# A change to a kernel

A Trainium2 kernel in Tile. Each change is traced through the code before it is run; then its result is given, and at the end why.

## The inputs

From the reference program:

~~~python
D_MODEL = 2048
BATCH = 1
SEQ = 512
DEPTH = 2
N_MIXERS = 2
N_FOX = (DEPTH + 1) // 2
N_RWKV = DEPTH // 2
FOX_HEAD_DIM = 64
FOX_HEADS = D_MODEL // FOX_HEAD_DIM
Q_BLOCK = 128
RWKV_HEAD_DIM = 64
RWKV_HEADS = D_MODEL // RWKV_HEAD_DIM
DECAY_LORA = max(32, int(round(1.8 * math.sqrt(D_MODEL) / 32)) * 32)
ICLR_LORA = max(32, int(round(1.8 * math.sqrt(D_MODEL) / 32)) * 32)
VRES_LORA = max(32, int(round(1.3 * math.sqrt(D_MODEL) / 32)) * 32)
N_SHIFT_MIX = 6
NORM_EPS = 1e-6
LNX_EPS = 64e-5
kernel_name = "fox_rwkv7_interleaved_adaln_trunk"
_drawn_inputs = setup_inputs
def setup_inputs(seed: int = 0) -> dict:
    key = jax.random.key(seed)
    ks = iter(jax.random.split(key, 40))
    D, H = D_MODEL, FOX_HEADS
    def nrm(shape, scale):
        return jax.random.normal(next(ks), shape, jnp.float32) * scale
    def uni(shape, lo, hi):
        return jax.random.uniform(next(ks), shape, jnp.float32, minval=lo, maxval=hi)
    return {
        "x": nrm((BATCH, SEQ, D), 1.0),
        "c": nrm((BATCH, D), 1.0),
        "norm_w": 1.0 + nrm((DEPTH, D), 0.02),
        "w_mod": nrm((DEPTH, D, 3 * D), D ** -0.5),
        "b_mod": nrm((DEPTH, 3 * D), 0.02),
        "fox_w_in": nrm((N_FOX, D, 4 * D + H), D ** -0.5),
        "fox_b_f": uni((N_FOX, H), 1.0, 4.0),
        "fox_q_norm_w": 1.0 + nrm((N_FOX, FOX_HEAD_DIM), 0.02),
        "fox_k_norm_w": 1.0 + nrm((N_FOX, FOX_HEAD_DIM), 0.02),
        "fox_w_out": nrm((N_FOX, D, D), D ** -0.5),
        "rwkv_mu": uni((N_RWKV, N_SHIFT_MIX, D), 0.0, 1.0),
        "rwkv_w_in": nrm((N_RWKV, 4, D, D), D ** -0.5),
        "rwkv_w0": uni((N_RWKV, D), -6.0, -1.0),
        "rwkv_w1": nrm((N_RWKV, D, DECAY_LORA), D ** -0.5),
        "rwkv_w2": nrm((N_RWKV, DECAY_LORA, D), 0.5 * DECAY_LORA ** -0.5),
        "rwkv_a0": nrm((N_RWKV, D), 0.1),
        "rwkv_a1": nrm((N_RWKV, D, ICLR_LORA), D ** -0.5),
        "rwkv_a2": nrm((N_RWKV, ICLR_LORA, D), 0.5 * ICLR_LORA ** -0.5),
        "rwkv_v0": nrm((N_RWKV, D), 0.1),
        "rwkv_v1": nrm((N_RWKV, D, VRES_LORA), D ** -0.5),
        "rwkv_v2": nrm((N_RWKV, VRES_LORA, D), 0.5 * VRES_LORA ** -0.5),
        "rwkv_k_k": 0.85 + nrm((N_RWKV, D), 0.02),
        "rwkv_k_a": 1.0 + nrm((N_RWKV, D), 0.02),
        "rwkv_r_k": nrm((N_RWKV, RWKV_HEADS, RWKV_HEAD_DIM), 0.1),
        "rwkv_lnx_w": 1.0 + nrm((N_RWKV, D), 0.02),
        "rwkv_lnx_b": nrm((N_RWKV, D), 0.02),
        "rwkv_w_out": nrm((N_RWKV, D, D), D ** -0.5),
    }
def setup_inputs(seed=0):
    import zlib
    import numpy as np
    out = dict(_drawn_inputs(seed))
    spreads = {}
    factors = {'norm_w': 3.114,
     'fox_q_norm_w': 8.0,
     'fox_k_norm_w': 8.0,
     'rwkv_a0': 3.169,
     'rwkv_v0': 2.924,
     'rwkv_lnx_w': 40.631,
     'rwkv_lnx_b': 39.123,
     'rwkv_k_k': 4.902,
     'rwkv_k_a': 2.676}
    for name, (base, spread) in spreads.items():
        noise = np.random.default_rng([zlib.crc32(name.encode()), seed]).standard_normal(out[name].shape)
        drawn = base * np.exp(spread * noise) if base else spread * noise
        out[name] = __import__('jax').numpy.asarray(drawn.astype(out[name].dtype))
    for name, factor in factors.items():
        out[name] = (out[name] * factor).astype(out[name].dtype)
    return out
~~~

## The kernel

This version passes the check below. Parts that the changes do not touch are left out, as marked.

~~~python
from contextlib import ExitStack, contextmanager
from heapq import heappop, heappush
import numpy as np
import concourse.bass as bass
import concourse.tile as tile
from concourse import mybir
from concourse.masks import make_identity
F = mybir.dt.float32
R = mybir.dt.float32r
AF = mybir.ActivationFunctionType
OP = mybir.AluOpType
AX = mybir.AxisListType
PSUM = bass.MemoryType.PSUM
DRAM = bass.MemoryType.DRAM
P = 128
T = 512
D = 2048
KT = D // P
WK = 4
H = 32
DH = 64
C = 64
NCH = T // C
NJ, UC = 4, 2
NG, NU = KT // NJ, NCH // UC
LW, LA_, LV = 96, 96, 64
NS0 = 32 + 5 * P
NS1 = 6 * P
NL = LW + LA_ + LV
EDEC = float(np.exp(-0.5))
LN2 = float(np.log(2.0))
V_NW, V_BM, V_MU = 0, 2, 8
V_W0, V_A0, V_V0, V_KK, V_KA, V_RK, V_LW, V_LB = 14, 15, 16, 17, 18, 19, 20, 21
V_C = 22
NV = 23
def wtiles(w):
    n = w.shape[1] // P
    return np.ascontiguousarray(w.reshape(KT, P, n, P).transpose(2, 1, 0, 3))
def lay(x, c, norm_w, w_mod, b_mod, fox_w_in, fox_b_f, fox_q_norm_w, fox_k_norm_w,
# ... lines 40 to 63 left out
    o["qkw"] = ac(np.stack([np.tile(fox_q_norm_w[0], 2), np.tile(fox_k_norm_w[0], 2)], 1))
    o["bf"] = ac(fox_b_f.T)
    return {k: ac(v, dtype=np.float32) for k, v in o.items()}
class InOrder:
    def __init__(self, tc, engine):
        self.tc, self.engine, self.on, self.last, self.clock = tc, engine, False, None, None
    def __getattr__(self, name):
        f = getattr(self.engine, name)
        def issue(*a, **k):
            with ExitStack() as s:
                if self.on and self.last is not None:
                    s.enter_context(self.tc.issue_after(self.last.ins))
                self.last = f(*a, **k)
            if self.clock and name in ("matmul", "transpose"):
                o, n = a[0], 1
                for d in o.shape[1:]:
                    n *= d
                w = o.shape[0] if a[1].shape[0] > 64 else o.shape[0] * a[1].shape[0] / P
                self.clock.t += (1 if a[2].dtype == R else 4) * n * w / P / 2400
            return self.last
        return issue
    @contextmanager
    def behind(self):
        on, self.on = self.on, True
        yield
        self.on = on
class Flow:
    def __init__(self):
        self.t, self.n, self.heap = 0, 0, []
    def start(self, at, task):
        self.n += 1
        heappush(self.heap, (at, self.n, task))
    def run(self):
        while self.heap and self.heap[0][0] <= self.t:
            at, _, task = heappop(self.heap)
            d = next(task, None)
            if d is not None:
                self.start(max(at, self.t - 0.8) + d, task)
    def drain(self):
        while self.heap:
            self.t = max(self.t, self.heap[0][0])
            self.run()
def body(ctx, tc, a, out, dbg=None, stop=0):
# ... lines 107 to 110 left out
    cp = ctx.enter_context(tc.tile_pool(name="cp", bufs=1))
    wp = ctx.enter_context(tc.tile_pool(name="wp", bufs=4))
# ... lines 113 to 115 left out
    def act_pool(name, bufs):
        ast.close()
        cur["a"] = ast.enter_context(tc.tile_pool(name=name, bufs=bufs, side="right",
                                                   reuse_waits="tile"))
    pst = ExitStack()
    ctx.callback(pst.close)
    def psum(name, **tags):
        pst.close()
        cur["p"] = pst.enter_context(tc.tile_pool(name=name, bufs=1, space=PSUM,
                                                  reuse_waits="tile"))
        cur["t"] = tags
        assert sum(tags.values()) <= 8
    dr = ctx.enter_context(tc.tile_pool(name="dr", bufs=1, space=DRAM))
    def bank(tag, bufs=None):
        return cur["p"].tile([P, T], F, tag=tag, bufs=cur["t"][tag], name=tag)
    vecs = cp.tile([P, NV, KT], F, name="vecs")
    sp.dma_start(vecs, a["vecs"])
    qkw = cp.tile([P, 2], F, name="qkw")
    bf = cp.tile([32, 1], F, name="bf")
    ident = cp.tile([P, P], F, name="ident")
    make_identity(nc, ident)
    blk = cp.tile([P, P], F, name="blk")
# ... lines 138 to 140 left out
    onesD = cp.tile([P, P], F, name="onesD")
    pool.memset(onesD, 1.0 / D)
    eps = cp.tile([P, 1], F, name="eps")
    pool.memset(eps, 1e-6)
    one = cp.tile([P, 1], F, name="one")
# ... lines 146 to 148 left out
    qwn = cp.tile([P, 1], F, name="qwn")
    pool.tensor_scalar(qwn, qkw[:, 0:1], DH ** -0.5, None, op0=OP.mult)
    bsc = cp.tile([P, 2, KT], F, name="bsc")
    for l in range(2):
        pool.tensor_scalar(bsc[:, l, :], vecs[:, V_BM + 3 * l + 1, :], 1.0, None, op0=OP.add)
    mraw = cp.tile([P, 4, 2 * KT], F, name="mraw")
    shift = cp.tile([P, 2, KT], F, name="shift")
    scale = cp.tile([P, 2, KT], F, name="scale")
    gate = cp.tile([P, 2, KT], F, name="gate")
    lneps = cp.tile([P, 1], F, name="lneps")
    pool.memset(lneps, 64e-5)
    nfloor = cp.tile([P, 1], F, name="nfloor")
    pool.memset(nfloor, -2.0 ** 26 * 1e-24 / DH)
    floor = cp.tile([P, 1], F, name="floor")
    pool.memset(floor, 2.0 ** 26 * 1e-24 / DH)
    oka = cp.tile([P, KT], F, name="oka")
    pool.tensor_scalar(oka, vecs[:, V_KA, :], -1.0, 1.0, op0=OP.mult, op1=OP.add)
    omu = cp.tile([P, 3, KT], F, name="omu")
# ... lines 167 to 169 left out
    lnb = cp.tile([P, 1], F, name="lnb")
    pool.memset(lnb, 10.0 * LN2)
    center = cp.tile([P, P], F, name="center")
    pool.tensor_tensor(out=center, in0=ident, in1=blk, op=OP.subtract)
    blkr = cp.tile([P, P], R, name="blkr")
    centerr = cp.tile([P, P], R, name="centerr")
    vfT = dr.tile([KT, P, T], F, name="vfT")
    x1d = dr.tile([KT, P, T], F, name="x1d")
    qrow = dr.tile([4, H, T], F, name="qrow")
    krow = dr.tile([4, H, T], F, name="krow")
    h1d = dr.tile([KT, P, T + 1], F, name="h1d")
    atd = dr.tile([NG, P, NU, NJ, UC * C], F, name="atd")
    bkd = dr.tile([NG, P, NU, 2, NJ, UC * C], F, name="bkd")
    qtd = dr.tile([KT, P, NCH, C], F, name="qtd")
    mld = dr.tile([4, P, 32, 32], F, name="mld")
    qld = dr.tile([4, P, 32, 32], F, name="qld")
    kTd = dr.tile([KT, P, T], F, name="kTd")
    ipd = dr.tile([NG, P, NU, NJ, UC * C], F, name="ipd")
    aad = dr.tile([KT, P, T], F, name="aad")
    svd = dr.tile([KT, P, T], F, name="svd")
    rTd = dr.tile([NG, P, NU, NJ, UC * C], F, name="rTd")
    vvd = dr.tile([NG, P, NU, NJ, UC * C], F, name="vvd")
    vtd = dr.tile([NG, T, 2, NJ, DH], F, name="vtd")
    ypd = dr.tile([NG, P, NU, NJ, UC * C], F, name="ypd")
    gd = dr.tile([KT, P, T], F, name="gd")
    mxd = dr.tile([3, KT, P, T], F, name="mxd")
    ogd = dr.tile([KT, P, T], F, name="ogd")
    zrd = dr.tile([KT, P, T], F, name="zrd")
    def act_hi(hi, src):
        act.activation(hi, src, AF.Copy)
    def split(hi, lo, src):
        act_hi(hi, src)
        dve.tensor_tensor(out=lo, in0=src, in1=hi, op=OP.subtract)
    def new_act(k):
        hi = cur["a"].tile([P, T], R, tag="hi", name="hi")
        lo = cur["a"].tile([P, T], R, tag="lo", name="lo")
        return hi, lo
    def wload(src, nk, m, tag="", pool_=None, bufs=None):
        q = pool_ or wp
        raw = q.tile([P, nk, m], F, tag="raw" + tag, name="raw", bufs=bufs or (3 if q is wp else None))
        sp.dma_start(raw, src)
        hi = q.tile([P, nk, m], R, tag="whi" + tag, name="whi", bufs=bufs)
        lo = q.tile([P, nk, m], R, tag="wlo" + tag, name="wlo", bufs=bufs)
        split(hi, lo, raw)
        return hi, lo
    def mm3(o, w, k, x, first, last, m0=0, m1=P):
        wh, wl = w
        xh, xl = x
        pe.matmul(o, wh[:, k, m0:m1], xh, start=first, stop=False)
        pe.matmul(o, wl[:, k, m0:m1], xh, start=False, stop=False)
        pe.matmul(o, wh[:, k, m0:m1], xl, start=False, stop=last)
    def proj(src, A):
        o = bank("pj")
        for h in range(0, KT, WK):
            w = wload(src[:, h:h + WK, :], WK, P)
            for k in range(WK):
                mm3(o, w, k, A[h + k], h + k == 0, h + k == KT - 1)
        return o
    mdone = set()
    def mod_unit(mp, cb, l, part, t):
        for h in range(2):
            s = slice(h * D // 2, (h + 1) * D // 2)
            w = mp.tile([P, D // 2], F, tag="wm", name="wm", bufs=3)
# ... lines 233 to 246 left out
    def silu_c(mp):
        cb = mp.tile([P, D], F, name="cb", bufs=1)
        cs = mp.tile([P, KT], F, name="cs", bufs=1)
        i = act.activation(cs, vecs[:, V_C], AF.Silu)
        return cb, cs, i
    def table(name, after):
        with tc.issue_after(after.ins):
            i = act.preload_act_table_set(name)
        return tc.issue_after(i.ins)
    def rstd_of(q, src, e, ev, tag, refine=True, bufs=None):
        r = q.tile([P, T], F, tag=tag, name=tag, bufs=bufs)
        act.activation(r, src, AF.Ln, bias=e)
        act.activation(r, r, AF.Exp, scale=-0.5)
        if refine:
            u = q.tile([P, T], F, tag=tag + "u", name=tag + "u", bufs=1)
            dve.scalar_tensor_tensor(out=u, in0=src, scalar=ev, in1=r, op0=OP.add, op1=OP.mult)
            dve.scalar_tensor_tensor(out=u, in0=u, scalar=-0.5, in1=r, op0=OP.mult, op1=OP.mult)
            dve.scalar_tensor_tensor(out=r, in0=u, scalar=1.5, in1=r, op0=OP.add, op1=OP.mult)
        return r
    def load(q, src, tag, shape=(P, T), bufs=None):
        t = q.tile(list(shape), F, tag=tag, name=tag, bufs=bufs)
        sp.dma_start(t, src)
        return t
    freed, spent = set(), set()
    PLEAD = 4
    def backbone(fl, tiles, at, ready, ends, pairs=(), lead=6, pre=()):
# ... lines 273 to 287 left out
        def fetch(n):
            i, h = parts[n]
            raw = wp.tile([P, WK, P], F, tag="raw", name="raw", bufs=3)
# ... lines 291 to 294 left out
            hi = wp.tile([P, WK, P], R, tag="whi", name="whi")
            lo = wp.tile([P, WK, P], R, tag="wlo", name="wlo")
# ... lines 297 to 300 left out
        def ending(task, i):
            yield from task
            freed.add(i)
# ... lines 304 to 335 left out
    NZ = 9
    A = []
    act_pool("ap0", 16)
    psum("ps0", pj=2, ss=1, S=2, tr=2, pv=1)
    with ExitStack() as s0:
        lq = s0.enter_context(tc.tile_pool(name="lq", bufs=2, reuse_waits="tile"))
# ... lines 342 to 344 left out
        zq = zst.enter_context(tc.tile_pool(name="zs", bufs=1, side="right", reuse_waits="tile"))
        cbp = cst.enter_context(tc.tile_pool(name="cb", bufs=1, side="right", reuse_waits="tile"))
        zs = [zq.tile([P, T], F, name=f"zs{i}") for i in range(NZ)]
        with tc.tile_pool(name="st0", bufs=2, reuse_waits="tile") as q:
# ... lines 349 to 351 left out
            def xload(k):
                x = q.tile([P, T], F, tag=f"r{k}", name=f"x{k}", bufs=1)
                sp.dma_start(x, a["xT"][k])
                xs.append(x)
            def wm_load(n, parts=1):
                if n >= 2 * KT:
                    return
                w = q.tile([P, D], F, tag="wm", name="wm", bufs=3)
                m = D // parts
                for i in range(parts):
                    sp.dma_start(w[:, i * m:(i + 1) * m],
                                 a["wmodT"][0, (1 - n % 2) * KT + n // 2][:, i * m:(i + 1) * m])
                wms.append(w)
            def mod0(n, parts=1):
                if n >= 2 * KT:
                    return
                k, part, w, m = n // 2, 1 - n % 2, wms[n], D // parts
                acc = (bsc[:, 0, k:k + 1] if part else vecs[:, V_BM, k:k + 1])
                for i in range(parts):
                    s = slice(i * m, (i + 1) * m)
                    o = (scale if part else shift)[:, 0, k:k + 1] if i == parts - 1 else \
                        mraw[:, part, i:i + 1]
                    dve.tensor_tensor_reduce(out=w[:, s], in0=w[:, s], in1=cb[:, s], scale=1.0,
                                             scalar=acc, op0=OP.mult, op1=OP.add, accum_out=o)
                    acc = o
            rws, ws = {}, {}
            def w_load(k):
                if k < KT:
                    rws[k] = q.tile([P, 1, NS0], F, tag="raws", name="raw")
                    sp.dma_start(rws[k], a["wst0"][k:k + 1].rearrange("k p n -> p k n"))
            def w_hi(k):
                if k < KT:
                    hi = q.tile([P, 1, NS0], R, tag="whis", name="whi")
                    act_hi(hi, rws[k])
                    ws[k] = hi, q.tile([P, 1, NS0], R, tag="wlos", name="wlo")
            def operand(k):
                if k >= KT:
                    return
                xn = q.tile([P, T], F, tag="xn", name="xn")
# ... lines 391 to 403 left out
            def z_load(n):
                if n < len(zt):
                    j, g = zt[n]
                    zraw[n] = wp.tile([P, WK, P], F, tag="raw", name="raw", bufs=3)
                    sp.dma_start(zraw[n], a["wz"][j][:, g * WK:g * WK + WK, :])
            def z_split(n):
                if n < len(zt):
                    hi = wp.tile([P, WK, P], R, tag="whi", name="whi")
                    lo = wp.tile([P, WK, P], R, tag="wlo", name="wlo")
                    split(hi, lo, zraw.pop(n))
                    zw[n] = hi, lo
            def z_unit(n, i):
                j, g = zt[n]
                if i == 0:
                    zo[n] = bank("pj")
                mm3(zo[n], zw[n], i, A[g * WK + i], i == 0, i == WK - 1)
                if i == WK - 1:
                    zend.append(n)
            def zadds():
                while zend:
                    n = zend.pop(0)
                    j, g = zt[n]
                    if g == 0:
                        act.activation(zs[j], zo.pop(n), AF.Copy)
                    else:
                        dve.tensor_tensor(out=zs[j], in0=zs[j], in1=zo.pop(n), op=OP.add)
# ... lines 430 to 448 left out
            for k in range(KT):
                sq = q.tile([P, T], F, tag=("sq", "xn")[k % 2], name="sq")
# ... lines 451 to 462 left out
            rstd = q.tile([P, T], F, tag="rs0", name="rs0", bufs=1)
# ... lines 464 to 468 left out
            u = q.tile([P, T], F, tag="sq", name="rs0u")
# ... lines 470 to 524 left out
        fl = Flow()
# ... lines 526 to 530 left out
        q = sq0.enter_context(tc.tile_pool(name="at", bufs=2, reuse_waits="tile"))
        cmask = q.tile([P, T], F, name="cmask", bufs=1)
# ... lines 533 to 535 left out
        def until(i):
            while i is not None and i not in ends:
                yield 0.2
        def norm(j, i, o, e):
# ... lines 540 to 543 left out
            sq = q.tile([P, T], F, tag="sq", name="sq", bufs=1)
            act.activation(sq, o, AF.Square)
            yield 0.6
            h = q.tile([P, T], R, tag="sqh", name="h", bufs=1)
            l = q.tile([P, T], R, tag="sql", name="l", bufs=1)
# ... lines 549 to 556 left out
            r = q.tile([P, T], F, tag="rs", name="rs", bufs=1)
# ... lines 558 to 560 left out
            u = q.tile([P, T], F, tag="sq", name="rsu", bufs=1)
# ... lines 562 to 565 left out
            t = q.tile([P, T], F, tag="t", name="t")
# ... lines 567 to 572 left out
        HS = (slice(0, 64), slice(64, 128))
        OFF = [0, 1, 3, 6]
        def gates(fp):
            u, e, lf = (q.tile([P, T], F, tag="Sm", name=n, bufs=3)[0:32] for n in "uel")
# ... lines 577 to 584 left out
            on, cum = (q.tile([P, T], F, tag=f"pT{i}0", name="on", bufs=1)[0:32]
# ... lines 586 to 590 left out
            for i, (sg, row, r0) in enumerate(((1.0, qrow, 2), (-1.0, krow, 0))):
                hr = q.tile([P, T], R, tag=f"k1{i}", name="cr", bufs=1)[0:32]
                pr = q.tile([P, 10 * P], F, tag="pr", name="cs")
# ... lines 594 to 604 left out
        def score(qk, pr, i):
# ... lines 606 to 608 left out
            S = bank("S")
# ... lines 610 to 612 left out
            Sm = q.tile([P, T], F, tag="Sm", name="Sm", bufs=3)
            mx = q.tile([P, 3], F, tag="mx", name="mx", bufs=6)
# ... lines 615 to 622 left out
            rc = q.tile([P, 1], F, tag="rc", name="rc", bufs=4)
            dve.reciprocal(rc, mx[:, 2:3])
            pool.tensor_scalar(pi, pi, rc, 1.0, op0=OP.mult, op1=OP.mult)
        def pair(j):
# ... lines 627 to 629 left out
            qs, ks = (q.tile([68, 2, T], R, tag=n + "2", name=n + "2", bufs=1) for n in "qk")
# ... lines 631 to 633 left out
            for h in range(2):
                s, t = HS[h], HS[1 - h]
                q1, k1 = (q.tile([P, T], R, tag=f"{n}1{h}", name=n + "1", bufs=1)
# ... lines 637 to 652 left out
            for h in range(2):
                prs.append(q.tile([P, 10 * P], F, tag="pr", name="pr"))
# ... lines 655 to 662 left out
            for h in range(2):
                ts = []
                for b in range(4):
# ... lines 666 to 671 left out
                    t = q.tile([P, m], F, tag=f"pT{h}{b}", name="pT", bufs=1)
# ... lines 673 to 687 left out
            t = lq.tile([P, T], F, tag="og", name="og")
# ... lines 689 to 692 left out
        def values(j, o, e):
            yield from until(e)
            vT = q.tile([P, T], F, tag="vT", name="vT", bufs=1)
# ... lines 696 to 702 left out
            v = q.tile([P, 4, P], F, tag="vt", name="vt", bufs=3)
# ... lines 704 to 706 left out
        def first():
            t = lq.tile([P, T], F, tag="z", name="k0")
            act.activation(t, st[2], AF.Copy)
            fl.start(fl.t, norm(0, 0, st[1], None))
            yield 4
            fl.start(fl.t, norm(0, 1, t, None))
            fl.start(fl.t + 4, gates(st[0]))
            yield 4
            fl.start(fl.t, norm(1, 0, st[4], None))
            fl.start(fl.t + 6, values(0, st[3], None))
            yield 3
            fl.start(fl.t, norm(1, 1, st[5], None))
        def zfin(j, o, e):
            yield from until(e)
            z = q.tile([P, T], F, tag="zt", name="zt", bufs=2)
            act.activation(z, o, AF.Copy)
            yield 0.6
            pool.tensor_tensor(out=zs[j], in0=zs[j], in1=z, op=OP.add)
            yield 1.5
            sp.dma_start(zrd[j], zs[j])
        def mods(us):
            for u in us:
                fl.start(fl.t, mod_unit(q, cb, *u))
                yield MOD
        def zed(j, o, e):
            z = lq.tile([P, T], F, tag="z", name="z")
# ... lines 733 to 764 left out
        def gatings():
# ... lines 766 to 771 left out
            xp.append(s0.enter_context(tc.tile_pool(name="x1", bufs=1)))
            gz.append(gst.enter_context(tc.tile_pool(name="gz", bufs=1, reuse_waits="tile")))
# ... lines 774 to 778 left out
        def halve(k, g):
            G.append(new_act(k))
            act_hi(G[k][0], g)
            yield 0.6
            dve.tensor_tensor(out=G[k][1], in0=g, in1=G[k][0], op=OP.subtract)
            ready.add((id(G), k))
        def gathering():
            for k in range(KT - 2):
                while k not in gdone or (id(A), k) not in spent:
                    yield 0.1
                fl.start(fl.t, halve(k, gs[k]))
                yield 0.3
        def output(j, o, e):
            xr = load(lq, a["xT"][j], "z")
            yield from until(e)
            x = xp[0].tile([P, T], F, name=f"x1{j}")
# ... lines 795 to 798 left out
            if j == 0:
                act.preload_act_table_set("natural_log_exp_and_others")
                acc.append(xp[0].tile([P, T], F, name="acc"))
                act.activation(acc[0], x, AF.Square)
            else:
                sq = lq.tile([P, T], F, tag="og", name="sq")
# ... lines 805 to 811 left out
        free = {"g0": 4}
# ... lines 813 to 820 left out
        fl.start(70, mods([(0, 2, t) for t in range(KT)] + [(1, 1, t) for t in range(KT)] +
                         [(1, 0, t) for t in range(KT)] + [(1, 2, t) for t in range(KT)]))
        fl.start(0, gatings())
        tiles = [(a["wz"][j], A, zfin, j, KT - WK) for j in range(NZ)]
# ... lines 825 to 831 left out
        at = {}
# ... lines 833 to 839 left out
        ss = bank("ss")
# ... lines 841 to 848 left out
        A = []
        ks = [bank(t) for t in ("pj", "pj", "x", "x", "S", "S")]
        with tc.tile_pool(name="st1", bufs=2, reuse_waits="tile") as q:
            rws, ws, xns, hps, gms, mks = ({} for _ in range(6))
            def w_load(k):
                if k < KT:
                    rws[k] = q.tile([P, 1, NS1], F, tag="raws", name="raw", bufs=3)
                    sp.dma_start(rws[k], a["wst1"][k:k + 1].rearrange("k p n -> p k n"))
            def w_hi(k):
                if k < KT:
                    hi = q.tile([P, 1, NS1], R, tag="whis", name="whi", bufs=3)
                    act_hi(hi, rws[k])
                    ws[k] = hi, q.tile([P, 1, NS1], R, tag="wlos", name="wlo", bufs=3)
            def hidden(k):
                if k >= KT:
                    return
                xn = q.tile([P, T], F, tag="xn", name="xn")
                dve.scalar_tensor_tensor(out=xn, in0=x1[k], scalar=scale[:, 1, k:k + 1],
                                         in1=rstd1, op0=OP.mult, op1=OP.mult)
                xns[k] = xn
            def shifted(k):
                if k >= KT:
                    return
                xn = xns.pop(k)
                hp = hps[k] = q.tile([P, T + 1], F, tag="hp", name="hp", bufs=5)
                pool.memset(hp[:, 0:1], 0.0)
                act.activation(hp[:, 1:], xn, AF.Identity, bias=shift[:, 1, k:k + 1])
                sp.dma_start(h1d[k], hp)
                g = gms[k] = q.tile([P, T], F, tag="g", name="g", bufs=4)
                act.activation(g, hp[:, 1:], AF.Copy, scale=omu[:, 0, k:k + 1])
            def mix(k):
                if k >= KT:
                    return
                m = mks[k] = q.tile([P, T], F, tag="m", name="m")
                dve.scalar_tensor_tensor(out=m, in0=hps[k][:, 0:T],
                                         scalar=vecs[:, V_MU + 2, k:k + 1], in1=gms.pop(k),
                                         op0=OP.mult, op1=OP.add)
                A.append(new_act(k))
                act_hi(A[k][0], m)
            def mixr(k):
                if k >= KT:
                    return
                m = q.tile([P, T], F, tag="mr", name="mr")
                hp = hps.pop(k)
                act.activation(m, hp[:, 1:], AF.Copy, scale=omu[:, 1, k:k + 1])
                dve.scalar_tensor_tensor(out=m, in0=hp[:, 0:T], scalar=vecs[:, V_MU, k:k + 1],
                                         in1=m, op0=OP.mult, op1=OP.add)
                sp.dma_start(mxd[1, k], m)
            def w_lo(k):
                if k < KT:
                    dve.tensor_tensor(out=ws[k][1], in0=rws.pop(k), in1=ws[k][0],
                                      op=OP.subtract)
            def low(k):
                if k < KT:
                    dve.tensor_tensor(out=A[k][1], in0=mks.pop(k), in1=A[k][0],
                                      op=OP.subtract)
# ... lines 905 to 919 left out
            for k in range(KT):
# ... lines 921 to 929 left out
                for i, o in enumerate(ks):
                    mm3(o, w, 0, A[k], k == 0, k == KT - 1, i * P, (i + 1) * P)
    def col(v, j):
        return vecs[:, v, j:j + 1]
    def c3(t):
        return t.rearrange("p (c t) -> p c t", c=NCH)
    def u3(t):
        return t.rearrange("p (u t) -> p u t", u=NU)
    def of(d, j):
        return d[j // NJ][:, :, j % NJ]
    fl = Flow()
    NK = KT - len(ks)
    mq = ctx.enter_context(tc.tile_pool(name="mq", bufs=2, reuse_waits="tile"))
    vst = ExitStack()
    ctx.callback(vst.close)
    vq = vst.enter_context(tc.tile_pool(name="vq", bufs=2, reuse_waits="tile"))
    pools = ExitStack()
    ctx.callback(pools.close)
    q = pools.enter_context(tc.tile_pool(name="kq", bufs=2, reuse_waits="tile"))
# ... lines 949 to 953 left out
    def until(i):
        while i not in ends:
            yield 0.2
    NHP = 5
    free = {"m": NHP, "eI": 1, "eN": 1, "bk": 1, "B": 1, "gab": 12, "qt": 5, "chunk": 4, "prk": 2, "bv": 2, "z": 2, "sv": 1, "vf": 2}
    rings = {"S": {}, "x": {}}
    def need(tag):
        r = rings[tag]
        while len(r) > 1 and r[len(r) - 2] > fl.t:
            yield 0.2
        r[len(r)] = 1e9
        return len(r) - 1
    def need2(tag):
        r = rings[tag]
        while any(r[i] > fl.t for i in range(max(0, len(r) - 2), len(r))):
            yield 0.1
        n = len(r)
        r[n] = r[n + 1] = 1e9
        return n, n + 1
    def read(tag, n):
        rings[tag][n] = fl.t + 0.7
    def means(q, w, x, th, tl):
        hi = q.tile([P, T], R, tag=th, name="mhi")
        lo = q.tile([P, T], R, tag=tl, name="mlo")
        act_hi(hi, x)
        yield 0.6
        dve.tensor_tensor(out=lo, in0=x, in1=hi, op=OP.subtract)
        yield 1.8
        n = yield from need("S")
        ss = bank("S")
        pe.matmul(ss, w, hi, start=True, stop=False)
        pe.matmul(ss, w, lo, start=False, stop=True)
        return ss, n
    def take(tag):
        while not free[tag]:
            yield 0.2
        free[tag] -= 1
    def mixed(i, to, old, k, m):
        while len(to) < k or k and (id(old), k - 1) not in spent:
            yield 0.1
        to.append(new_act(k))
        act_hi(to[k][0], m)
        yield 0.5
        e = pool if (k + 1) % (2, 2, 99)[i] == 0 else dve
        e.tensor_tensor(out=to[k][1], in0=m, in1=to[k][0], op=OP.subtract)
        ready.add((id(to), k))
        free["m"] += 1
    def mixing(i, to, old):
        for k in range(KT):
            while (i, k) not in premixed:
                yield 0.2
            yield from take("m")
            fl.start(fl.t + 2, mixed(i, to, old, k, load(mq, mxd[i, k], "hp", bufs=NHP)))
            yield 0.1
    premixed = {(1, k) for k in range(KT)}
    def keep(j, o):
        t = mq.tile([P, T], F, tag="z", name="kt")
        act.activation(t, o, AF.Copy)
        yield 1.5
        sp.dma_start(kTd[j], t)
    lspan = ((0, LW), (LW, LW + LA_), (NL - P, NL))
    lb, la = [], []
    def lora_k(q, k):
        if k == 0:
            lb.extend(bank(t) for t in "SSy")
        hp = load(mq, h1d[k], "hp", (P, T + 1), bufs=NHP)
        raw = load(q, a["lora"][k], "rawl", (P, NL))
        yield 4
        wh = q.tile([P, 1, NL], R, tag="whl", name="whl")
        wl = q.tile([P, 1, NL], R, tag="wll", name="wll")
        act_hi(wh[:, 0], raw)
        ns = (1, 4, 3)
        ms = [q.tile([P, T], F, tag=f"m{n}", name="m", bufs=1 + (n == 3)) for n in ns]
        d = q.tile([P, T], F, tag="d", name="d")
        pool.tensor_tensor(out=d, in0=hp[:, 0:T], in1=hp[:, 1:], op=OP.subtract)
        ts = [tuple(q.tile([P, T], R, tag=f"m{x}{n}", name="m" + x) for x in "hl") for n in ns]
        yield 1.4
        for i in range(5):
            if i == 1:
                dve.tensor_tensor(out=wl[:, 0], in0=raw, in1=wh[:, 0], op=OP.subtract)
            if i < 3:
                dve.scalar_tensor_tensor(out=ms[i], in0=d,
                                         scalar=vecs[:, V_MU + ns[i], k:k + 1],
                                         in1=hp[:, 1:], op0=OP.mult, op1=OP.add)
            if 1 <= i < 4:
                act_hi(ts[i - 1][0], ms[i - 1])
            if 2 <= i:
                e = pool if i - 2 < 1 else dve
                e.tensor_tensor(out=ts[i - 2][1], in0=ms[i - 2], in1=ts[i - 2][0],
                                op=OP.subtract)
            yield 0.7
        yield 1
        sp.dma_start(mxd[0, k], ms[2])
        premixed.add((0, k))
        for t, o, (m0, m1) in ((ts[i], lb[i], lspan[i]) for i in (1, 2, 0)):
            mm3(o[0:m1 - m0, :], (wh, wl), 0, t, k == 0, k == KT - 1, m0, m1)
            yield 1
        if k == KT - 1:
            lb.append(None)
    def lora_act(q):
        for o, (m0, m1), fn, nm in zip(lb, lspan, (AF.Tanh, AF.Copy), "wa"):
            t = q.tile([m1 - m0, T], F, tag="t", name="t", bufs=1)
            act.activation(t, o[0:m1 - m0], fn)
            h = q.tile([m1 - m0, T], R, tag=nm + "h", name=nm + "h", bufs=1)
            l = q.tile([m1 - m0, T], R, tag=nm + "l", name=nm + "l", bufs=1)
            split(h, l, t)
            la.append((h, l))
        t = q.tile([2 * LV, T], F, tag="t", name="t", bufs=1)
# ... lines 1062 to 1064 left out
        h = q.tile([2 * LV, T], R, tag="vh", name="vh", bufs=1)
        l = q.tile([2 * LV, T], R, tag="vl", name="vl", bufs=1)
# ... lines 1067 to 1071 left out
    def lora_w(q, g, n):
        nm, rows = (("w2", LW), ("a2", LA_), ("v2", LV))[n]
        raw = load(q, a[nm][:, g * T:(g + 1) * T], "w2r", (rows, T), bufs=3)
        if n == 2:
            wh = q.tile([2 * LV, T], R, tag="v2h", name="v2h", bufs=2)
        else:
            wh = q.tile([rows, T], R, tag="w2h", name="w2h", bufs=4)
            wl = q.tile([rows, T], R, tag="w2l", name="w2l", bufs=4)
# ... lines 1080 to 1088 left out
    def lora_up(q, j, n):
# ... lines 1090 to 1099 left out
        t = q.tile([P, T], F, tag="sig", name="sig", bufs=6)
        yield 0.7
        i = act.activation(t, o, AF.Sigmoid, bias=col(v, j))
        if n == 0:
            yield 0.8
            ip = q.tile([P, T], F, tag="ip", name="ip", bufs=3)
# ... lines 1106 to 1116 left out
    def values(j, o, e):
        while (j, 2) not in ups:
            yield 0.2
        yield from take("vf")
        yield from take("sv")
        sv = load(vq, svd[j], "sv", bufs=1)
        vv = load(vq, vfT[j], "vf", bufs=2)
        yield 5
        yield from until(e)
        dve.tensor_tensor(out=vv, in0=vv, in1=o, op=OP.subtract)
        yield 0.7
        dve.tensor_tensor(out=vv, in0=vv, in1=sv, op=OP.mult)
        free["sv"] += 1
        yield 0.7
        dve.tensor_tensor(out=vv, in0=vv, in1=o, op=OP.add)
        freed.add(e)
        yield 3
        sp.dma_start(of(vvd, j), u3(vv))
        n = yield from need("S")
        tr = bank("S")
        for i in range(4):
            pe.transpose(tr[:, i * P:(i + 1) * P], vv[:, i * P:(i + 1) * P], ident)
        yield 1
        vt = vq.tile([P, 4, P], F, tag="vt", name="vt", bufs=1)
        act.activation(vt, tr.rearrange("p (i c) -> p i c", i=4), AF.Copy)
        read("S", n)
        yield 2.5
        for h in range(2):
            sp.dma_start(vtd[j // NJ].rearrange("(i p) h j d -> h j p i d", i=4)[h, j % NJ],
                         vt[:, :, DH * h:DH * h + DH])
        free["vf"] += 1
        vd.add(j)
    def mixz(q, k):
        yield from take("m")
        hp = load(mq, h1d[k], "hp", (P, T + 1), bufs=NHP)
        yield 5
        m = q.tile([P, T], F, tag="mm", name="m", bufs=2)
        act.activation(m, hp[:, 1:], AF.Copy, scale=omu[:, 2, k:k + 1])
        yield 1.5
        dve.scalar_tensor_tensor(out=m, in0=hp[:, 0:T], scalar=vecs[:, V_MU + 5, k:k + 1],
                                 in1=m, op0=OP.mult, op1=OP.add)
        free["m"] += 1
        yield 1.5
        sp.dma_start(mxd[2, k], m)
        premixed.add((2, k))
    md = set()
    gabs, eIs, qts = {}, [], []
    def keys(q, j):
        ip = q.tile([P, T], F, tag="ip", name="ip", bufs=2)
        sp.dma_start(u3(ip), of(ipd, j))
        kt = load(q, kTd[j], "kt", bufs=2)
        aa = load(q, aad[j], "aa", bufs=2)
        yield 8
        sq = q.tile([P, T], F, tag="sq", name="sq")
        act.activation(sq, kt, AF.Square, scale=col(V_KK, j))
        yield from take("eI")
        eI = eIs[0]
        act.activation(eI[:, :, 1:], c3(ip), AF.Exp, scale=-EDEC)
        yield 2.2
        ss, n = yield from means(q, blkr, sq, "mh", "ml")
        yield 0.7
        t = q.tile([P, T], F, tag="t", name="t")
        act.activation(t, ss, AF.Relu, scale=2.0 ** 26, bias=nfloor)
        read("S", n)
        act.activation(t, t, AF.Ln, bias=floor)
        act.activation(t, t, AF.Exp, scale=-0.5, bias=lnb)
        yield from take("eN")
        eN = q.tile([P, NCH, C], F, tag="eN", name="eN")
        act.activation(eN, c3(ip), AF.Exp, scale=EDEC)
        yield 2
        kk = q.tile([P, NCH, C], F, tag="kk", name="kk")
        dve.scalar_tensor_tensor(out=kk, in0=c3(kt), scalar=col(V_KK, j), in1=c3(t),
                                 op0=OP.mult, op1=OP.mult)
        at = q.tile([P, NCH, C], F, tag="at", name="at", bufs=2)
        yield 0.7
        dve.scalar_tensor_tensor(out=at, in0=kk, scalar=-1.0, in1=eI[:, :, 0:C],
                                 op0=OP.mult, op1=OP.mult)
        free["eI"] += 1
        yield 0.7
        yield from take("bk")
        bk = q.tile([P, 2, NCH, C], F, tag="bk", name="bk")
        dve.tensor_tensor(out=kk, in0=kk, in1=c3(aa), op=OP.mult)
        yield 0.7
        dve.tensor_tensor(out=bk[:, 0], in0=kk, in1=eN, op=OP.mult)
        yield 0.7
        act.activation(aa, aa, AF.Identity, scale=col(V_KA, j), bias=oka[:, j:j + 1])
        yield 0.8
        dve.tensor_tensor(out=kk, in0=c3(aa), in1=c3(kt), op=OP.mult)
        yield 0.7
        dve.tensor_tensor(out=bk[:, 1], in0=kk, in1=eN, op=OP.mult)
        free["eN"] += 1
        yield 1
        sp.dma_start(of(atd, j), u3(at.rearrange("p c t -> p (c t)")))
        for i in range(2):
            sp.dma_start(bkd[j // NJ][:, :, i, j % NJ], u3(bk[:, i].rearrange("p c t -> p (c t)")))
        yield 1.5
        yield from take("gab")
        gab = q.tile([P, 2, 4, C], F, tag="gab", name="gab", bufs=12)
        ns = yield from need2("S")
        gs = [bank("S") for _ in ns]
        for c in range(4):
            for h in range(2):
                pe.matmul(gs[h][:, c * P:(c + 1) * P],
                          bk[HS[h], 0, 2 * c:2 * c + 2].rearrange("p c t -> p (c t)"),
                          at[HS[h], 2 * c:2 * c + 2].rearrange("p c t -> p (c t)"),
                          start=True, stop=True)
        yield 0.7
        for h in range(2):
            g3 = gs[h].rearrange("p (c t) -> p c t", c=4)
            act.activation(gab[0:64, h], g3[0:64, :, 0:C], AF.Copy)
            act.activation(gab[64:128, h], g3[64:128, :, C:P], AF.Copy)
            read("S", ns[h])
            yield 0.7
        gabs[j] = gab
# ... lines 1231 to 1245 left out
    def invert(q, grp):
# ... lines 1247 to 1249 left out
        m = q.tile([P, 32, 32], F, tag="lane", name="lane", bufs=2)
        sp.dma_start(m, mld[grp])
        for s in range(1, 31):
            n = 31 - s
            t = q.tile([P, s, n], F, tag="lt", name="lt")
# ... lines 1255 to 1266 left out
    def inverse(q, js):
        RS = (slice(0, 32), slice(32, 64)), (slice(64, 96), slice(96, 128))
# ... lines 1269 to 1280 left out
        for qt in qs:
            t11 = q.tile([P, NCH, 32], F, tag="t11", name="t11", bufs=2)
# ... lines 1283 to 1296 left out
        for i in range(2):
            us = q.tile([P, NCH, 32], F, tag="us", name="us", bufs=2)
# ... lines 1299 to 1326 left out
    HS = (slice(0, 64), slice(64, 128))
    OS = (slice(64, 128), slice(0, 64))
    QP, GP, svs, staged = [], [], {}, {}
    def stage(q, g, u):
        rt = q.tile([P, NJ, UC, C], F, tag="rt", name="rt", bufs=2)
        sp.dma_start(rt.rearrange("p j c t -> p j (c t)"), rTd[g][:, u])
        bk = q.tile([P, NJ, UC, 2, C], F, tag="bk", name="bk", bufs=2)
# ... lines 1334 to 1340 left out
        prk = q.tile([P, NJ, UC, C], F, tag="prk", name="prk", bufs=2)
        sp.dma_start(prk.rearrange("p j c t -> p j (c t)"), ipd[g][:, u])
        yield STW
        eI = q.tile([P, NJ, UC, C], F, tag="eI", name="eI", bufs=2)
        act.activation(eI, prk, AF.Exp, scale=-EDEC)
        yield 1
        dec = q.tile([P, NJ, UC], F, tag="dec", name="dec", bufs=3)
# ... lines 1348 to 1359 left out
        for c in range(UC):
            yield from take("chunk")
            m = NCH * g + UC * u + c
            L, SV = ([q.tile([P, NJ] + w, F, tag=f"{m}{h}", name=f"{m}{h}", bufs=4)
# ... lines 1364 to 1379 left out
    def products(q, m, c, L, SV, qp, bk, eI, dec):
# ... lines 1381 to 1413 left out
        tok = q.tile([P, NJ, 2, C], F, tag="tok", name="tok", bufs=4)
# ... lines 1415 to 1417 left out
    def bonus(q, g, u, prk):
        vv = q.tile([P, T], F, tag="vv", name="vv", bufs=1)
# ... lines 1420 to 1426 left out
        bv = q.tile([P, T], F, tag="bv", name="bv", bufs=2)
# ... lines 1428 to 1432 left out
    def hop():
        n = fl.t // HOP
        while fl.t // HOP == n:
            yield 0.1
    def recur(q):
        for m in range(NG * NCH):
# ... lines 1439 to 1455 left out
            xs = q.tile([P, NJ, C], F, tag="xs", name="xs", bufs=2)
# ... lines 1457 to 1491 left out
    def normed(q, g, u, y):
        ys = q.tile([P, T], F, tag="ys", name="ys")
        act.activation(ys, y, AF.Copy)
        while (g, u) not in staged:
# ... lines 1496 to 1500 left out
        dc = q.tile([P, T], F, tag="ys", name="dc")
        sq = q.tile([P, T], F, tag="sq", name="sq", bufs=2)
# ... lines 1503 to 1529 left out
    def recept(j, o, e):
        yield from until(e)
        t = mq.tile([P, T], F, tag="z", name="r")
        act.activation(t, o, AF.Copy)
        yield 1.5
        sp.dma_start(of(rTd, j), u3(t))
        rd.add(j)
    def gated(j, o, e):
        yield from until(e)
        yield from take("z")
        z = mq.tile([P, T], F, tag="z", name="z")
# ... lines 1541 to 1543 left out
        while j not in yd:
            yield 0.2
        yp = mq.tile([P, T], F, tag="yp", name="yp", bufs=1)
# ... lines 1547 to 1559 left out
    def halve(k, g):
        G.append(new_act(k))
        act_hi(G[k][0], g)
        yield 0.6
        dve.tensor_tensor(out=G[k][1], in0=g, in1=G[k][0], op=OP.subtract)
        ready.add((id(G), k))
    def gated_act(k, g):
        while len(G) < k or k and (id(Az), k - 1) not in spent:
            yield 0.1
        yield from halve(k, g)
        free["m"] += 1
    def gathering():
        for k in range(KT - 2):
            while k not in zd:
                yield 0.2
            yield from take("m")
            fl.start(fl.t + 2.5, gated_act(k, load(mq, gd[k], "hp", bufs=NHP)))
            yield 0.1
    def output(j, o, e):
        yield from take("m")
        x = load(mq, x1d[j], "hp", bufs=NHP)
        yield from until(e)
        dve.scalar_tensor_tensor(out=x, in0=o, scalar=gate[:, 1, j:j + 1], in1=x,
                                 op0=OP.mult, op1=OP.add)
        sp.dma_start(out[j], x)
        free["m"] += 1
    def kept(j, o, e):
        yield from until(e)
        yield from keep(j, o)
    STW = 5
    DG, DINV = (3,), 32
    HOP = 3.9
    INV, KEY = 54, 9.8
    def side(q):
        for j, o in enumerate(ks):
            fl.start(0, keep(j, o))
        for k in range(KT):
            fl.start(fl.t, lora_k(q, k))
            yield 5.2
        while len(lb) < 4:
            yield 0.2
        yield 0.5
        pools.close()
        q = pools.enter_context(tc.tile_pool(name="uq", bufs=2, reuse_waits="tile"))
        for n in range(3):
            fl.start(fl.t, lora_w(q, 0, n))
        rmask = q.tile([P, NCH, C], F, name="rmask", bufs=1)
# ... lines 1607 to 1611 left out
        for j in range(KT):
            for n in range(3):
# ... lines 1614 to 1616 left out
                yield 0.8
        while len(ups) < 3 * KT:
            yield 0.2
        yield 3
        pools.close()
        kp = pools.enter_context(tc.tile_pool(name="kp", bufs=1, reuse_waits="tile"))
        eIs.append(kp.tile([P, NCH, C + 1], F, name="eI"))
        for i in range(5):
            qts.append(kp.tile([P, NCH, C], F, name=f"qt{i}"))
            for r in (32, 96):
                pool.memset(qts[i][r:r + 32, :, 0:32], 0.0)
        pool.memset(eIs[0][:, :, 0:1], 1.0)
        for j in range(KT):
            if "v" in dbg:
                print("keys", j, fl.t, len(ends))
            fl.start(fl.t, keys(kp, j))
            fl.start(fl.t + 5, mixz(kp, j))
            yield KEY
        while len(qd) < KT or len(premixed) < 3 * KT:
            yield 0.2
        yield 3
        pools.close()
        rk = pools.enter_context(tc.tile_pool(name="rk", bufs=1, reuse_waits="tile"))
        for i in range(4):
            QP.append([rk.tile([P, NJ, C], F, name=f"QP{i}{h}") for h in range(2)])
            GP.append([rk.tile([P, NJ, C], F, name=f"GP{i}{h}") for h in range(2)])
# ... lines 1643 to 1645 left out
        def stages():
            for n in range(NG * NU):
                g, u = divmod(n, NU)
                while any(NJ * g + i not in rd for i in range(NJ)):
                    yield 0.2
                yield from stage(rk, g, u)
        fl.start(fl.t, stages())
        fl.start(fl.t, recur(rk))
    fl.start(0, side(q))
    Av, Ar, Az, G = [], [], [], []
    ready = {(id(A), k) for k in range(KT)}
    at = {}
    tiles = [(a["wk1"][j], A, kept, j) for j in range(KT - NK, KT)]
# ... lines 1659 to 1663 left out
        e.on = True
# ... lines 1665 to 1672 left out
def build(nc, arrays, dbg=(), stop=0):
    a = {k: nc.dram_tensor("in_" + k, v.shape, mybir.dt.from_np(v.dtype),
                           kind="ExternalInput").ap() for k, v in arrays.items()}
    out = nc.dram_tensor("out_0_dram", (KT, P, T), F, kind="ExternalOutput").ap()
    d = {k: nc.dram_tensor("dbg_" + k, s, F, kind="ExternalOutput").ap() for k, s in dbg}
    with tile.TileContext(nc) as tc, ExitStack() as ctx:
        body(ctx, tc, a, out, d, stop)
    return out
def kernel(**inputs):
    import concourse.bacc as bacc
    from concourse.bass_utils import run_bass_kernel_spmd
    arrays = lay(**{k: np.asarray(v) for k, v in inputs.items()})
    nc = bacc.Bacc("TRN2", target_bir_lowering=False, num_devices=1)
    build(nc, arrays)
    r = run_bass_kernel_spmd(nc, [{"in_" + k: v for k, v in arrays.items()}], core_ids=[0])
    o = r.results[0]["out_0_dram"]
    return np.ascontiguousarray(o.reshape(D, T).T)[None]
~~~

## The check

Each version is built for the chip and then run in the instruction-level simulator with its race detector on. The run must end, and the outputs must be finite and agree with the reference within bounds. A version can fail by a data race, a semaphore race, a deadlock, NaN or inf, wrong values, a read of memory that it has not written, or a refusal by the build. The simulator fills memory that was never written with NaN and refuses most reads of bytes that still belong to an earlier tile. Tile gives a tile its slot at its first write; tiles of one tag take their slots in the order in which the code first writes them, while other ready work may be reordered; a deadlock over slots is found when the kernel is built.

## Change 1, to the kernel above

~~~diff
--- before.py
+++ after.py
@@ -29,6 +29,7 @@
 NL = LW + LA_ + LV
 EDEC = float(np.exp(-0.5))
 LN2 = float(np.log(2.0))
+HP = 32
 V_NW, V_BM, V_MU = 0, 2, 8
 V_W0, V_A0, V_V0, V_KK, V_KA, V_RK, V_LW, V_LB = 14, 15, 16, 17, 18, 19, 20, 21
 V_C = 22
@@ -1009,13 +1010,33 @@
     def keep(j, o):
         t = mq.tile([P, T], F, tag="z", name="kt")
         act.activation(t, o, AF.Copy)
+        sq = vq.tile([P, T], F, tag="sv", name="sq", bufs=1)
+        act.activation(sq, o, AF.Square, scale=col(V_KK, j))
+        hi = vq.tile([P, T], R, tag="vf", name="sqh", bufs=2)
+        act_hi(hi, sq)
         yield 1.5
         sp.dma_start(kTd[j], t)
+        fl.start(fl.t, summed(j, sq, hi))
+    def summed(j, sq, hi):
+        lo = vq.tile([P, T], R, tag="vf", name="sql", bufs=2)
+        dve.tensor_tensor(out=lo, in0=sq, in1=hi, op=OP.subtract)
+        yield 2.5
+        while not nb:
+            yield 0.2
+        w = pick[:, HP - 2 - 2 * j:2 * HP - 2 - 2 * j]
+        pe.matmul(nb[0][0:HP], w, hi, start=len(nd) == 0, stop=False)
+        pe.matmul(nb[0][0:HP], w, lo, start=False, stop=len(nd) == KT - 1)
+        nd.add(j)
+    nb, nd, rk_ = [], set(), []
+    pick = vq.tile([P, 2 * HP - 2], R, name="pick", bufs=1)
+    pool.memset(pick.bitcast(F), 0.0)
+    act.activation(pick[:, HP - 2:HP], blk[:, 0:P:DH], AF.Copy)
     lspan = ((0, LW), (LW, LW + LA_), (NL - P, NL))
     lb, la = [], []
     def lora_k(q, k):
         if k == 0:
             lb.extend(bank(t) for t in "SSy")
+            nb.append(bank("y"))
         hp = load(mq, h1d[k], "hp", (P, T + 1), bufs=NHP)
         raw = load(q, a["lora"][k], "rawl", (P, NL))
         yield 4
@@ -1150,7 +1171,7 @@
         yield from take("m")
         hp = load(mq, h1d[k], "hp", (P, T + 1), bufs=NHP)
         yield 5
-        m = q.tile([P, T], F, tag="mm", name="m", bufs=2)
+        m = q.tile([P, T], F, tag="mm", name="m")
         act.activation(m, hp[:, 1:], AF.Copy, scale=omu[:, 2, k:k + 1])
         yield 1.5
         dve.scalar_tensor_tensor(out=m, in0=hp[:, 0:T], scalar=vecs[:, V_MU + 5, k:k + 1],
@@ -1160,33 +1181,29 @@
         sp.dma_start(mxd[2, k], m)
         premixed.add((2, k))
     md = set()
-    gabs, eIs, qts = {}, [], []
+    gabs, eIs, qts, spread = {}, [], [], []
     def keys(q, j):
         ip = q.tile([P, T], F, tag="ip", name="ip", bufs=2)
         sp.dma_start(u3(ip), of(ipd, j))
         kt = load(q, kTd[j], "kt", bufs=2)
         aa = load(q, aad[j], "aa", bufs=2)
         yield 8
-        sq = q.tile([P, T], F, tag="sq", name="sq")
-        act.activation(sq, kt, AF.Square, scale=col(V_KK, j))
         yield from take("eI")
         eI = eIs[0]
         act.activation(eI[:, :, 1:], c3(ip), AF.Exp, scale=-EDEC)
-        yield 2.2
-        ss, n = yield from means(q, blkr, sq, "mh", "ml")
-        yield 0.7
-        t = q.tile([P, T], F, tag="t", name="t")
-        act.activation(t, ss, AF.Relu, scale=2.0 ** 26, bias=nfloor)
-        read("S", n)
-        act.activation(t, t, AF.Ln, bias=floor)
-        act.activation(t, t, AF.Exp, scale=-0.5, bias=lnb)
         yield from take("eN")
         eN = q.tile([P, NCH, C], F, tag="eN", name="eN")
         act.activation(eN, c3(ip), AF.Exp, scale=EDEC)
-        yield 2
+        yield 0.8
+        n = yield from need("S")
+        t = bank("S")
+        pe.matmul(t, spread[0][:, j], rk_[0], start=True, stop=False)
+        pe.matmul(t, spread[0][:, j], rk_[1], start=False, stop=True)
+        yield 0.9
         kk = q.tile([P, NCH, C], F, tag="kk", name="kk")
         dve.scalar_tensor_tensor(out=kk, in0=c3(kt), scalar=col(V_KK, j), in1=c3(t),
                                  op0=OP.mult, op1=OP.mult)
+        read("S", n)
         at = q.tile([P, NCH, C], F, tag="at", name="at", bufs=2)
         yield 0.7
         dve.scalar_tensor_tensor(out=at, in0=kk, scalar=-1.0, in1=eI[:, :, 0:C],
@@ -1621,6 +1638,17 @@
         pools.close()
         kp = pools.enter_context(tc.tile_pool(name="kp", bufs=1, reuse_waits="tile"))
         eIs.append(kp.tile([P, NCH, C + 1], F, name="eI"))
+        while len(nd) < KT:
+            yield 0.2
+        r = kp.tile([HP, T], F, tag="kk", name="rk")
+        act.activation(r, nb[0][0:HP], AF.Relu, scale=2.0 ** 26, bias=nfloor[0:HP])
+        act.activation(r, r, AF.Ln, bias=floor[0:HP])
+        act.activation(r, r, AF.Exp, scale=-0.5, bias=lnb[0:HP])
+        rk_.extend(kp.tile([HP, T], R, name="rk" + x) for x in "hl")
+        split(*rk_, r)
+        spread.append(kp.tile([HP, KT, P], R, name="spread"))
+        act.activation(spread[0].rearrange("p j (h c) -> p (j h) c", h=2),
+                       ident[0:HP, 0:HP].unsqueeze(2).broadcast_to([HP, HP, DH]), AF.Copy)
         for i in range(5):
             qts.append(kp.tile([P, NCH, C], F, name=f"qt{i}"))
             for r in (32, 96):
~~~

### Trace

1. The diff in order.
- `HP = 32` is a new constant.
- `keep`: adds `sq` (vq, tag "sv", bufs=1), `hi` (vq, tag "vf", bufs=2), two ACT instructions, and the start of `summed`.
- `summed`: `lo` (vq, tag "vf", bufs=2), one DVE subtract, two matmuls into `nb[0][0:32]`.
- `pick`: [128, 62] R in vq, zeroed through `bitcast(F)`, with columns 30 and 31 filled from `blk`.
- `lora_k`, k=0: a further bank of tag "y".
- `mixz`: "mm" drops from 2 slots to the pool's 1.
- `keys`: drops `sq`, the `means` call and the Relu/Ln/Exp chain; `t` becomes an "S" bank written by two matmuls with `spread` and `rk_`; `read("S", n)` moves behind `kk`.
- `side`: after opening kp, waits for `nd`, builds `rk_` and `spread`.

2. Indices of `pick`. `w = pick[:, 30-2j : 62-2j]`. j=0 takes columns 30..61, so the filled pair falls on output rows 0 and 1. j=7 takes 16..47, rows 14 and 15. j=15 takes 0..31, rows 30 and 31. The width is always 32 and the largest column 61 fits in 62. Each matmul adds zero to the other rows. `blk[:, 0:P:DH]` picks columns 0 and 64, one for each head, so the sums match what `blkr` gave before if the block matrix has the same value in each block, as `center = ident - blk` needs.

3. Flags on `nb[0]`. Is `first_mm` issued once? `start=len(nd) == 0` is read and `nd.add(j)` follows with no yield between, so only the first task through has it. `stop` is set when `len(nd) == 15`. Sixteen tasks accumulate on partitions 0..31 of one bank; nothing else shares that tile. The Trainium skill says `first_mm` clears the bank on the quadrants written, here quadrant 0, which all the matmuls cover. That closes.

4. Bank "y". The `psum` call of this phase is in left-out lines. Tags "pj", "x" and "S" are each used with two banks; whether "y" has two cannot be read here, and nothing is rested on it.

5. `spread` and `rk_`. `spread` is [32, 16, 128]; its view "p (j h) c" is [32, 32, 64], equal to the broadcast shape. `spread[:, j]` is [32, 128], with row 2j+h set on columns 64h..64h+63, so `t` row 64h+c receives `rk` row 2j+h. K=32 and M=128 are legal. `r` (tag "kk") is written before `keys` writes its own "kk", and `split` reads it last, so that slot comes free. `rk_` and `spread` are both filled before `keys` is started by `side`. `kk` now reads one PSUM operand, `t`, with `kt` from SBUF: one PSUM tensor input, which is allowed.

6. Space in kp: five 2 KiB tiles go ("sq", "mh", "ml", "t", one "mm") if no left-out line keeps them; 2+2+8 KiB arrive. The growth is small and the total cannot be formed.

7. Slots of vq in `keep`. The first trips are decided by `side`, whose printed lines are
`for j, o in enumerate(ks): fl.start(0, keep(j, o))`, with `ks` holding six banks. All six tasks enter the heap at time 0. `Flow.run` pops every task whose time is at most `fl.t`, and a resumed task re-enters at `max(at, self.t - 0.8) + d`. With d = 1.5 that is at least `fl.t + 0.7`, later than `fl.t`. So all six first parts are traced before any task passes `yield 1.5`, whatever `fl.t` is.

8. The traced order is therefore: kt0, sq0, hi0; kt1, sq1, hi1; up to kt5, sq5, hi5; only later the DMAs and `summed`, with lo0 first. For tag "sv" the order of first writes is sq0, sq1, ... sq5. For tag "vf" it is hi0, hi1, hi2, ... hi5, lo0, and so on.

9. Can sq1 get its slot? "sv" has one slot, held by sq0 until its last reader. The readers are `act_hi(hi, sq)` and, in `summed`, `dve.tensor_tensor(out=lo, in0=sq, in1=hi, ...)`, that is the instruction writing lo0. So sq1 waits for lo0.

10. Can lo0 run ahead of sq1? It is on another engine, and other ready work may be reordered. But lo0 writes a "vf" tile, and that tag's first writes follow code order, so lo0 comes after hi1..hi5. hi1 is `act_hi(hi, sq)` on sq1, hence waits for sq1. The cycle is sq1 → lo0 → hi1 → sq1.

11. Would a larger "sv" ring break it? This tests whether the finding depends on one tag. hi0 and hi1 fill the two "vf" slots. hi2 needs hi0 released; hi0 is read by the lo0 subtract and by `pe.matmul(nb[0][0:HP], w, hi, ...)` after it. lo0 stands behind hi2 in the same tag. hi2 → release of hi0 → lo0 → hi2 is a second cycle on its own.

12. Does a counter hold the tasks apart? `free` has "sv": 1 and "vf": 2, but only `values` calls `take("vf")` and `take("sv")`; `keep` and `summed` take nothing. The older tile `kt`, tag "z" with two slots, had no such trouble: its release needs only `sp.dma_start(kTd[j], t)`, which claims no slot of "z". The new reader of `sq` and `hi` does claim one.

13. Remaining places. `pick` is zeroed through an fp32 view and then partly rewritten as R; the Trainium skill does not say how the builder treats that. `mixz` with one "mm" slot: the next write waits for the store of the previous one, a DMA that claims no "mm" slot, so it only slows. In `keys`, `need("S")` is released by `read` once `kk` is traced, and `kk` needs no further "S" bank.

14. Weighing. The arithmetic of the new head sums traces correctly. The slot order in vq closes two cycles in the very first six tasks, independent of timing. This is met at build, before any value is computed. The forecast is a deadlock over slots.

Verdict before the run: it deadlocks (chance of passing: 5 in 100).

### Result

The version deadlocked.

~~~text
DeadlockException: Deadlock detected!
Tile hp_11786 (needed by I-11787, InstDMACopy from kernel.py::77) is waiting for a slot of tag 'hp' (without tag= or offset=, a tile's tag is its name) of pool 'mq' (bufs=5); all of that tag's slots are held by hp_11433, hp_11514, hp_11575, hp_11648, hp_11719.
Tile sq_11401 (needed by I-11402, InstActivation from kernel.py::77) is waiting for a slot of tag 'sv' of pool 'vq' (bufs=1); all of that tag's slots are held by sq_11395.
Tile raw_11543 (needed by I-11544, InstDMACopy from kernel.py::77) is waiting for a slot of tag 'raw' (without tag= or offset=, a tile's tag is its name) of pool 'wp' (bufs=3); all of that tag's slots are held by raw_11391, raw_11467, raw_11512.
Tile d_11633 (needed by I-11634, InstTensorTensor from kernel.py::77) is waiting for a slot of tag 'd' (without tag= or offset=, a tile's tag is its name) of pool 'kq' (bufs=2); all of that tag's slots are held by d_11484, d_11560.
Tile rawl_11577 (needed by I-11578, InstDMACopy from kernel.py::77) is waiting for a slot of tag 'rawl' (without tag= or offset=, a tile's tag is its name) of pool 'kq' (bufs=2); all of that tag's slots are held by rawl_11435, rawl_11516.
If the tiles on a line above must be live at the same time, raise bufs= for their tag or give some of them another tag.
  line 1714, in kernel: build(nc, arrays)
  line 1706, in build: with tile.TileContext(nc) as tc, ExitStack() as ctx:
~~~

## Trying a fix

Steps 9 to 11 found this: `sq_11401` waits for "sv", held by `sq_11395`; other listed waits (`hp`, `raw`, `d`, `rawl`) likely follow. The repair traces every "sv" and "vf" claim after its release: `summed` reloads `kTd[j]`, holds `take("sv")` through its matmuls, and `values` waits for `nd`.

~~~diff
--- before.py
+++ after.py
@@ -1011,21 +1011,25 @@
         t = mq.tile([P, T], F, tag="z", name="kt")
         act.activation(t, o, AF.Copy)
-        sq = vq.tile([P, T], F, tag="sv", name="sq", bufs=1)
-        act.activation(sq, o, AF.Square, scale=col(V_KK, j))
+        yield 1.5
+        sp.dma_start(kTd[j], t)
+        fl.start(fl.t, summed(j))
+    def summed(j):
+        while not nb:
+            yield 0.2
+        yield from take("sv")
+        sq = load(vq, kTd[j], "sv", bufs=1)
+        yield 3
+        act.activation(sq, sq, AF.Square, scale=col(V_KK, j))
         hi = vq.tile([P, T], R, tag="vf", name="sqh", bufs=2)
         act_hi(hi, sq)
-        yield 1.5
-        sp.dma_start(kTd[j], t)
-        fl.start(fl.t, summed(j, sq, hi))
-    def summed(j, sq, hi):
+        yield 1.2
         lo = vq.tile([P, T], R, tag="vf", name="sql", bufs=2)
         dve.tensor_tensor(out=lo, in0=sq, in1=hi, op=OP.subtract)
-        yield 2.5
-        while not nb:
-            yield 0.2
+        yield 1.5
         w = pick[:, HP - 2 - 2 * j:2 * HP - 2 - 2 * j]
         pe.matmul(nb[0][0:HP], w, hi, start=len(nd) == 0, stop=False)
         pe.matmul(nb[0][0:HP], w, lo, start=False, stop=len(nd) == KT - 1)
         nd.add(j)
+        free["sv"] += 1
     nb, nd, rk_ = [], set(), []
     pick = vq.tile([P, 2 * HP - 2], R, name="pick", bufs=1)
@@ -1137,5 +1141,5 @@
             tables.enter_context(table("natural_log_exp_and_others", i))
     def values(j, o, e):
-        while (j, 2) not in ups:
+        while (j, 2) not in ups or len(nd) < KT:
             yield 0.2
         yield from take("vf")
~~~

With one `summed` between `take("sv")` and its release, `hi` and `lo` fill the two "vf" slots and each next claim is traced after the matmuls that read them. No bytes are added to `vq`. `values` cannot enter before all 16 sums. Risks are hidden faults: the number of "y" banks, the space of `kp`, and the build's view of `pick`, zeroed through `bitcast(F)`. These keep the chance well below certain. Chance of passing: 66 in 100.

The patched version passed the check.

The run confirms the cause: without these claims in `keep`, the build ends and the values agree; the patched version was not run on a chip. The patch cures the fault. It gives up the square read straight from the PSUM bank, for sixteen reloads of `kTd[j]`, and lets one sum run at a time. Holding `values` behind all `KT` sums is more order than a count on "vf" would need. No run tested that hunk alone.

## Why change 1 failed

The case turns on a rule that the check states: tiles of one tag are first written in code order. When every slot of a tag is held by a tile whose release waits, directly or through that order in another tag, for a tile that cannot get its slot first, none of them comes free. Here the one "sv" slot waits for `lo0`, `lo0` stands behind `hi1` in "vf", and `hi1` needs `sq1`, which waits for the "sv" slot. A release that needs a later tile of its own tag is harmless while that tile still finds a slot: in the patched version `hi` is released only after `lo` is written, and `lo` has the second "vf" slot. Before the change the lines were protected by the order in which they were traced: the `keys` tasks started `KEY` apart, and each held `take("eI")` from before `means` until after its subtract, so the subtract that released `sq` waited behind no later task's `hi`.

On a chip. The build stops while the instructions are being ordered, so no program exists and nothing reaches a chip.

The trace in hindsight. The forecast was right, and by the real cause. Steps 8 to 10 decided it. The message confirms the "sv" half by name. The second cycle of step 11, on "vf" alone, follows from the code, but no line of the message names "vf".

Step 4 left the bank count of "y" open behind left-out lines; the patched version keeps `nb.append(bank("y"))`, so that line builds. Step 13's doubt about `pick.bitcast(F)` is settled the same way for the build and the simulator. Step 6 formed no total; the patched version keeps these kp tiles and builds, so they fit.

To carry over. When a change splits work over concurrently started tasks, write out the first writes of each pool tag across all tasks in traced order, and check that each claim finds a free slot, or one whose release does not itself wait for that claim. Follow the wait through the order within each tag as well as through the data, and count the slots: a release may depend on a later tile of the same tag if that tile can still get a slot.
